# A change to a kernel

A Trainium2 kernel in Tile. Each change is traced through the code before it is run; then its result is given, and at the end why.

## The inputs

From the reference program:

~~~python
D_MODEL = 1024
BATCH = 1
SEQ = 512
DEPTH = 1
D_BRANCH = 512
N_BRANCHES = 3
EPS = 1e-6
GMLP_CHUNK = 128
GMLP_GROUPS = 4
GMLP_GDIM = D_BRANCH // GMLP_GROUPS
GLA_HEADS = 4
GLA_DK = D_BRANCH // 2 // GLA_HEADS
GLA_DV = D_BRANCH // GLA_HEADS
GLA_GATE_RANK = 16
GLA_GATE_TAU = 16.0
GLA_CHUNK = 64
DSA_HEADS = 4
DSA_HDIM = D_BRANCH // DSA_HEADS
DSA_IDX_HEADS = 4
DSA_IDX_DIM = 64
DSA_QBLOCK = 128
DSA_TOPK_MAX = 256
N_BUCKETS = 32
MAX_DISTANCE = 128
N_GROUPS = 4
EXPERTS_PER_GROUP = 4
N_EXPERTS = N_GROUPS * EXPERTS_PER_GROUP
D_EXPERT = 256
TOPK_IN_GROUP = 2
IN_SIZES = (
    D_BRANCH, D_BRANCH,
    GLA_HEADS * GLA_DK, GLA_HEADS * GLA_DK,
    GLA_HEADS * GLA_DV, GLA_HEADS * GLA_DV,
    GLA_GATE_RANK,
    DSA_HEADS * DSA_HDIM, DSA_HEADS * DSA_HDIM, DSA_HEADS * DSA_HDIM,
    DSA_IDX_HEADS * DSA_IDX_DIM, DSA_IDX_DIM, DSA_IDX_HEADS,
    N_BRANCHES * D_MODEL,
)
N_IN = sum(IN_SIZES)
N_META = 16
BLOCK_Q = 128
META_PAD = BLOCK_Q - N_META
def setup_inputs(seed=0):
    out = dict(first_inputs(seed))
    for name, value in second_inputs(seed + 1).items():
        if name != "x":
            out[name + "_2"] = value
    return out
def setup_inputs(seed=0):
    import zlib
    import numpy as np
    out = dict(_drawn_inputs(seed))
    spreads = {}
    factors = {'gmlp_ln_g': 4.503,
     'gmlp_ln_b': 22.964,
     'gmlp_b_s': 2.959,
     'gla_b_gate': 6.052,
     'gla_norm_g': 3.163,
     'dsa_qnorm_g': 8.0,
     'dsa_knorm_g': 8.0,
     'b_branch_gate': 4.775,
     'b_group': 51.369,
     'b_router': 44.499,
     'b_forget_2': 4.888,
     'g_ffn2_post_2': 3.684,
     'rel_bias': 4.629}
    for name, (base, spread) in spreads.items():
        noise = np.random.default_rng([zlib.crc32(name.encode()), seed]).standard_normal(out[name].shape)
        drawn = base * np.exp(spread * noise) if base else spread * noise
        out[name] = __import__('jax').numpy.asarray(drawn.astype(out[name].dtype))
    for name, factor in factors.items():
        out[name] = (out[name] * factor).astype(out[name].dtype)
    return out
~~~

## The kernel

This version passes the check below. Parts that the changes do not touch are left out, as marked.

~~~python
import math
from contextlib import ExitStack
import numpy as np
import concourse.bass as bass
import concourse.tile as tile
from concourse import mybir
from concourse._compat import with_exitstack
import concourse._compat as _compat
def _quiet(msg, *args, **kwargs):
    pass
_compat.warn_once_per_call_stack = _quiet
try:
    _compat.log.warn_once_per_call_stack = _quiet
    bass.log.warn_once_per_call_stack = _quiet
except Exception:
    pass
F32 = mybir.dt.float32
F32R = mybir.dt.float32r
I32 = mybir.dt.int32
AF = mybir.ActivationFunctionType
OP = mybir.AluOpType
AX = mybir.AxisListType
S = 512
D = 1024
KT = 8
EPS = 1e-6
NMETA = 16
L2 = S + NMETA
FF = 2816
FT = FF // 128
VEC = {}
def _vec_layout():
    pos = 0
    for name, n in (
        ("c", 8), ("b_mod", 48), ("g_norm1", 8), ("g_norm2", 8), ("gla_norm_g", 1),
        ("dsa_qnorm_g", 1), ("dsa_knorm_g", 1), ("b_branch_gate", 24),
        ("g_ffn1_pre_2", 8), ("g_ffn1_post_2", 8), ("g_mix_pre_2", 8), ("g_mix_post_2", 8),
        ("g_ffn2_pre_2", 8), ("g_ffn2_post_2", 8), ("conv_w_2", 12),
    ):
        VEC[name] = (pos, n)
        pos += n
    return pos
NVEC = _vec_layout()
def _fm(w):
    k, n = w.shape
    return w.reshape(k // 128, 128, n // 128, 128).transpose(2, 1, 0, 3).reshape(n // 128, 128, k)
def _tm(w):
    k = w.shape[0]
    return w.reshape(k // 256, 2, 128, 512).transpose(0, 2, 1, 3).reshape(k // 256, 128, 1024)
def _t5_buckets(n):
    d = np.arange(n)
    large = 16 + (np.log(np.maximum(d, 16).astype(np.float32) / np.float32(16))
                  / np.float32(math.log(8.0)) * np.float32(16)).astype(np.int32)
    return np.where(d < 16, d, np.minimum(large, 31))
# ... lines 55 to 109 left out
        w = f[f"w_ffn{i}_in_2"][0].reshape(8, 128, 2, FT, 128)
        o[f"wf{i}"] = np.ascontiguousarray(w.transpose(3, 2, 1, 0, 4).reshape(2 * FT, 128, 1024))
        w = f[f"w_ffn{i}_out_2"][0]
        o[f"wo{i}"] = np.ascontiguousarray(
            w.reshape(FT, 128, 8, 128).transpose(2, 1, 0, 3).reshape(8, 128, FF))
    q, k, v, fg, cb, cc, ci, ga, gc = np.split(
        f["w_in_2"][0], np.cumsum([512, 512, 512, 8, 512, 512, 512, 1024]).tolist(), axis=1)
    fp = np.zeros((D, 128), np.float32)
    fp[:, :8] = fg
    parts = [_fm(fp), _fm(q), _fm(k), _tm(v)]
    cc, ci, cb = _fm(cc), _fm(ci), _fm(cb)
    for j in range(4):
        parts += [cc[j:j + 1], ci[j:j + 1], cb[j:j + 1]]
    for b, g in ((f["w_conv_branch_2"][0], gc), (f["w_attn_branch_2"][0], ga)):
        b = b.reshape(4, 128, 4, 2, 128).transpose(2, 1, 3, 0, 4).reshape(4, 128, 1024)
        g = _fm(g)
        for j in range(4):
            parts.append(b[j:j + 1])
            parts.append(g[2 * j:2 * j + 2])
    parts.append(_fm(f["w_out_2"][0]))
    o["wb"] = np.concatenate(parts, 0)
    o["meta"] = np.ascontiguousarray(f["meta_tokens_2"].T.reshape(8, 128, NMETA).transpose(1, 0, 2))
    o["b_forget"] = f["b_forget_2"].reshape(8, 1)
    o["cm"], o["lv"] = _consts()
    return o
def _consts():
    cm = np.zeros((128, 4, 128), np.float32)
    p = np.arange(128)
    cm[p, 0, p] = 1.0
    cm[p, 1, 127 - p] = 1.0
    cm[:, 2, :] = (p[None, :] >= p[:, None])
    cm[:, 3, :] = np.where(p[None, :] <= p[:, None], 0.0, -1e30)
    lv = np.zeros((128, 8, 128), np.float32)
    for i in range(7):
        h = 64 >> i
        s, t = p[:, None] // h, p[None, :] // h
        lv[:, i, :] = ((s % 2 == 0) & (t == s + 1))
    lv[p, 7, p] = 1
    return cm, lv
AHEAD = 250
BEHIND = 600
FETCH = 600
SPLIT = 100
NEG = -3.0e38
TAKEN = -3.4e38
@with_exitstack
def kernel_body(ctx: ExitStack, tc: tile.TileContext, A, out, dbg=None):
    nc = tc.nc
    ve, sc, te, gp, sy = nc.vector, nc.scalar, nc.tensor, nc.gpsimd, nc.sync
    cst = ctx.enter_context(tc.tile_pool(name="cst", bufs=1))
    wst = ctx.enter_context(tc.tile_pool(name="wst", bufs=3))
    psp = ctx.enter_context(tc.tile_pool(name="psp", bufs=4, space=bass.MemoryType.PSUM))
    drp = ctx.enter_context(tc.tile_pool(name="drp", bufs=1, space=bass.MemoryType.DRAM))
    def acc():
        return psp.tile([128, 512], F32, tag="acc", name="acc")
    def aux():
        return psp.tile([128, 512], F32, tag="aux", name="aux", bufs=3)
    def dump(name, ap):
        if dbg is not None and name in dbg:
            sy.dma_start(dbg[name], ap)
    vec = cst.tile([128, NVEC + 5], F32, name="vec")
    sy.dma_start(vec, A["vec"])
    def V(name, i=0, n=1):
        p = VEC[name][0]
        return vec[:, p + i:p + i + n]
    cm = cst.tile([128, 4, 128], F32, name="cm")
    sy.dma_start(cm, A["cm"])
    ident, anti, upper, caus = (cm[:, i, :] for i in range(4))
    io4 = vec[:, NVEC:NVEC + 4]
    slot = vec[:, NVEC + 4:NVEC + 5]
    ones_d = cst.tile([128, 1], F32, name="ones_d")
    ve.memset(ones_d, 1.0 / D)
    ones_h = cst.tile([128, 1], F32, name="ones_h")
    ve.memset(ones_h, 1.0 / 128)
    ones_1 = cst.tile([128, 128], F32, name="ones_1")
    ve.memset(ones_1, 1.0)
    background = []
    def wload(src, n=1024):
        for _ in range(2):
            if background:
                background.pop(0)()
        with tc.high_priority(offset=AHEAD):
            raw = wst.tile([128, 1024], F32, tag="raw", name="raw", bufs=4)
            sy.dma_start(raw[:, :n], src)
            hi = wst.tile([128, 1024], F32R, tag="whi", name="whi")
            sc.activation(hi[:, :n], raw[:, :n], AF.Copy)
            lo = wst.tile([128, 1024], F32R, tag="wlo", name="wlo")
            ve.tensor_tensor(lo[:, :n], raw[:, :n], hi[:, :n].bitcast(F32), OP.subtract)
        return hi, lo
    def split(hi, lo, src):
        sc.activation(hi, src, AF.Copy)
        ve.tensor_tensor(lo, src, hi.bitcast(F32), OP.subtract)
    def mm3(ps, wh, wl, xh, xl, first, last):
        te.matmul(ps, wh, xh, start=first, stop=False)
        te.matmul(ps, wh, xl, start=False, stop=False)
        te.matmul(ps, wl, xh, start=False, stop=last)
    def lin_fm(src, xh, xl, k0=0, kt=KT):
        wh, wl = wload(src)
        ps = acc()
        for k in range(kt):
            c = slice((k0 + k) * 128, (k0 + k + 1) * 128)
            mm3(ps, wh[:, c], wl[:, c], xh[:, k, :], xl[:, k, :], k == 0, k == kt - 1)
        return ps
    def lin_tm(srcs, xh, xl):
        pss = [acc() for _ in range(4)]
        n = 2 * len(srcs)
        for i, src in enumerate(srcs):
            wh, wl = wload(src)
            for j in range(2):
                k = 2 * i + j
                c = slice(j * 512, (j + 1) * 512)
                for t in range(4):
                    r = slice(t * 128, (t + 1) * 128)
                    te.matmul(pss[t], xh[:, k, r], wh[:, c], start=k == 0, stop=False)
                    te.matmul(pss[t], xl[:, k, r], wh[:, c], start=False, stop=False)
                    te.matmul(pss[t], xh[:, k, r], wl[:, c], start=False, stop=k == n - 1)
        return pss
    wa = A["wa"]
    wpos = [0]
    def wnext(n=1, arr=None):
        arr = wa if arr is None else arr
        p = wpos[0]
        wpos[0] += n
        return arr[p] if n == 1 else [arr[p + i] for i in range(n)]
    res = ctx.enter_context(tc.tile_pool(name="res", bufs=1))
    wk = ctx.enter_context(tc.tile_pool(name="wk", bufs=4))
    b1x = ExitStack()
    b1 = b1x.enter_context(tc.tile_pool(name="b1", bufs=1))
    def rtile(name):
        return res.tile([128, KT, L2], F32, name=name, tag="x")[:, :, NMETA:]
    def w(n=512):
        return wk.tile([128, L2], F32, tag="w", name="w")[:, :n]
    def wd(n=512):
        return wk.tile([128, L2], F32, tag="wd", name="wd", bufs=4)[:, :n]
    def small(n, tag, bufs=2):
        return wk.tile([128, n], F32, tag=tag, name=tag, bufs=bufs)
    def s8(name, dt=F32):
        return b1.tile([128, 4, 512], dt, tag="s8", name=name, bufs=10)
    cact = cst.tile([128, 8], F32, name="cact")
# ... lines 249 to 251 left out
    mod = cst.tile([128, 48], F32, name="mod")
    def modulation(macc, i):
        for k in range(8):
            raw = wst.tile([128, 1024], F32, tag="raw", name="raw", bufs=4)
            sy.dma_start(raw, A["wmod"][i, k])
            if k == 0:
                ve.tensor_scalar(macc, raw, cact[:, k:k + 1], None, OP.mult)
            else:
                ve.scalar_tensor_tensor(macc, raw, cact[:, k:k + 1], macc, OP.mult, OP.add)
        ps = aux()
        for j in range(8):
            te.matmul(ps[:, j:j + 1], macc[:, j * 128:(j + 1) * 128], ones_1[:, 0:1], start=True, stop=True)
        ve.tensor_tensor(mod[:, i * 8:(i + 1) * 8], ps[:, :8], V("b_mod", i * 8, 8), OP.add)
    xt = rtile("xt")
    sy.dma_start(xt, A["xT"])
    def rsqrt_cols(dst, st, n, eps=EPS):
        x = small(16, "rq_x")[:, :n]
        t = small(16, "rq_t")[:, :n]
        ve.tensor_scalar(x, st, eps, None, OP.add)
        ve.tensor_scalar(t.bitcast(I32), x.bitcast(I32), 1, None, OP.logical_shift_right)
        ve.tensor_scalar(dst.bitcast(I32), t.bitcast(I32), -1.0, float(0x5F3759DF), OP.mult, OP.add)
        for _ in range(3):
            ve.tensor_tensor(t, dst, dst, OP.mult)
            ve.scalar_tensor_tensor(t, t, -0.5, x, OP.mult, OP.mult)
            ve.scalar_tensor_tensor(dst, t, 1.5, dst, OP.add, OP.mult)
    def sq_sum(st, src, col, first, last, w=w):
        sq = w()
        sc.activation(sq, src, AF.Square)
        for t in range(4):
            te.matmul(st[:, t:t + 1], sq[:, t * 128:(t + 1) * 128], col, start=first and t == 0,
                      stop=last and t == 3)
    def spread(cols, w=w):
        dg = w()
        for t in range(4):
            ve.tensor_scalar(dg[:, t * 128:(t + 1) * 128], ident, cols[:, t:t + 1], None, OP.mult)
        ps = aux()
        te.matmul(ps, ones_1, dg, start=True, stop=True)
        return ps
    def stat():
        return psp.tile([128, 16], F32, tag="st", name="st", bufs=1)
    hh = b1.tile([128, KT, S], F32R, name="hh", tag="hh")
    hl = b1.tile([128, KT, S], F32R, name="hl", tag="hl")
    def mod_norm(xt, hh, hl, g, sh, scl, each=None):
# ... lines 295 to 300 left out
        av = cst.tile([128, 8], F32, name="av" + g)
# ... lines 302 to 309 left out
    for i in (1, 0):
        modulation(b1.tile([128, 1024], F32, tag="t4a", name="macc"), i)
# ... lines 312 to 319 left out
    iw = b1.tile([128, 4, 4], F32, name="iw")
    pw = aux()
    for t in range(4):
        te.matmul(pw[:, t * 4:t * 4 + 4], misc[96:100, t * 128:(t + 1) * 128], ident[96:100, 96:100],
                  start=True, stop=True)
    ve.tensor_copy(iw, pw[:, :16].rearrange("p (a b) -> p a b", a=4))
    gw2 = wd(256)
# ... lines 327 to 329 left out
    lgate = b1.tile([128, 4, 256], F32, tag="t4b", name="lgate")
    for t in range(4):
        pz = aux()
        te.matmul(pz[:, :256], misc[64:80, t * 128:(t + 1) * 128], gw2[64:80, :], start=True, stop=True)
        ve.tensor_tensor(lgate[:, t, :], pz[:, :256], gbg, OP.add)
    rb = cst.tile([32, 4], F32, name="rb")
# ... lines 336 to 338 left out
    pl = aux()
    te.matmul(pl[0:4, :384], rb, bkt[0:32, 0:384], start=True, stop=True)
    line = w()
    ve.tensor_copy(line[0:4, 0:384], pl[0:4, :384])
    linedr = drp.tile([4, 384], F32, name="linedr")
    sy.dma_start(linedr, line[0:4, 0:384])
    dtp = b1.tile([128, 4, 256], F32, tag="t4a", name="dtp")
    for h in range(4):
# ... lines 347 to 349 left out
        pd = aux()
        te.matmul(pd[:, :256], anti, hank[:, 0:256], start=True, stop=True)
        ve.tensor_copy(dtp[:, h, :], pd[:, :256])
    masks = [caus]
    for i in range(1, 4):
        n = (i + 1) * 128
        score = b1.tile([128, 512], F32, tag="mk", name="score", bufs=3)
        for h in range(4):
            b = 64 * (h % 2)
            pr = aux()
            te.matmul(pr[:, :n], iq[b:b + 64, h // 2, i * 128:n], ik[b:b + 64, :n], start=True, stop=True)
            r = wd()
            sc.activation(r[:, :n], pr[:, :n], AF.Relu)
            if h == 0:
                ve.tensor_scalar(score[:, :n], r[:, :n], iw[:, i, h:h + 1], None, OP.mult)
            else:
                ve.scalar_tensor_tensor(score[:, :n], r[:, :n], iw[:, i, h:h + 1], score[:, :n],
                                        OP.mult, OP.add)
        gp.affine_select(out=score[:, i * 128:n], in_=score[:, i * 128:n], compare_op=OP.is_ge,
                         fill=NEG, base=0, pattern=[[-1, 128]], channel_multiplier=1)
        m8 = small(8, "m8")
        with tc.high_priority(offset=-BEHIND):
            for _ in range(16):
                ve.max(out=m8, in_=score[:, :n])
# ... lines 374 to 395 left out
    for i in range(4):
        n = (i + 1) * 128
        py = psp.tile([128, 512], F32, tag="st", name="py", bufs=1)
        for h in range(4):
            pl = aux()
            te.matmul(pl[:, :n], q8[:, h, i * 128:n], k8[:, h, :n], start=True, stop=True)
            lg = wd()
            ve.scalar_tensor_tensor(lg[:, :n], pl[:, :n], 128 ** -0.5, masks[i][:, :n], OP.mult, OP.add)
            a = max(n - 256, 0)
            ve.tensor_tensor(lg[:, a:n], lg[:, a:n], dtp[:, h, 256 - (n - a):], OP.add)
            mx = small(1, "mx")
            ve.tensor_reduce(mx, lg[:, :n], AX.X, OP.max, negate=True)
            sm = small(1, "sm")
            sc.activation(lg[:, :n], lg[:, :n], AF.Exp, bias=mx, accum_out=sm)
# ... lines 410 to 421 left out
    def bg_piece(i, n, k):
        raw, macc = bg[:, k % 3, :], bg[:, 3, :]
        sy.dma_start(raw, A["wmod"][i, k][:, n * 512:(n + 1) * 512])
        if k == 0:
            ve.tensor_scalar(macc, raw, cact[:, k:k + 1], None, OP.mult)
        else:
            ve.scalar_tensor_tensor(macc, raw, cact[:, k:k + 1], macc, OP.mult, OP.add)
        if k == 7:
            ps = aux()
            for j in range(4):
                te.matmul(ps[:, j:j + 1], macc[:, j * 128:(j + 1) * 128], ones_1[:, 0:1], start=True, stop=True)
            m = i * 8 + n * 4
            ve.tensor_tensor(mod[:, m:m + 4], ps[:, :4], V("b_mod", m, 4), OP.add)
    for i in (2, 4, 3, 5):
        for n in range(2):
            for k in range(8):
                background.append(lambda i=i, n=n, k=k: bg_piece(i, n, k))
    def gelu2(dst, ps):
        t = w()
        sc.activation(t, ps, AF.Square)
        ve.tensor_scalar(t, t, 0.044715, 1.0, OP.mult, OP.add)
        ve.tensor_tensor(t, t, ps, OP.mult)
        sc.activation(t, t, AF.Tanh, scale=math.sqrt(2.0 / math.pi))
        ve.scalar_tensor_tensor(dst, t, 1.0, ps, OP.add, OP.mult)
# ... lines 446 to 454 left out
    rc = small(16, "rc")
    rsqrt_cols(rc[:, 0:4], mv.rearrange("p (t two) -> p t two", two=2)[:, :, 1], 4, 4 * EPS)
    gl = s8("gl")
    sy.dma_start(gl[:, 0, :], A["gmlp_ln"][0:1, :].to_broadcast([128, 512]))
# ... lines 459 to 469 left out
    for g in range(4):
        ps = aux()
        for c in range(4):
            te.matmul(ps[:, c * 128:(c + 1) * 128], uv[:, 4 + c, g * 128:(g + 1) * 128],
                      gl[:, 3, g * 128:(g + 1) * 128], start=True, stop=True)
        y = w()
        ve.tensor_tensor(y.rearrange("p (c t) -> p c t", c=4), ps.rearrange("p (c t) -> p c t", c=4),
# ... lines 477 to 479 left out
    lv = cst.tile([128, 8, 128], mybir.dt.uint8, name="lv")
    lvf = wst.tile([128, 1024], F32, tag="raw", name="lvf", bufs=4)
# ... lines 482 to 484 left out
    for i in range(4):
        ps = lin_fm(wnext(), hh, hl)
        sc.activation(gqk[:, i, :], ps, AF.Copy, scale=0.125 if i < 2 else 1.0)
    sr = s8("sr")
    for i in range(4):
# ... lines 490 to 496 left out
    bbh = cst.tile([128, 24], F32, name="bbh")
    ve.tensor_scalar(bbh, V("b_branch_gate", 0, 24), 0.5, None, OP.mult)
    merged = rtile("merged")
    def branch(n, yh, yl, fin=None):
        for j in range(4):
            bh, bl = wload(wnext())
            for i in range(2):
# ... lines 504 to 506 left out
                sc.activation(th, pg, AF.Tanh, bias=bbh[:, n * 8 + m:n * 8 + m + 1], scale=0.5)
                pu = acc()
                for k in range(4):
                    c = slice((i * 4 + k) * 128, (i * 4 + k + 1) * 128)
                    mm3(pu, bh[:, c], bl[:, c], yh[:, k, :], yl[:, k, :], k == 0, k == 3)
                if n == 0:
                    ve.scalar_tensor_tensor(merged[:, m, :], th, 1.0, pu, OP.add, OP.mult)
                else:
                    ve.scalar_tensor_tensor(th, th, 1.0, pu, OP.add, OP.mult)
                    ve.tensor_tensor(merged[:, m, :], merged[:, m, :], th, OP.add)
# ... lines 517 to 527 left out
    for ti in range(2):
        ps = aux()
        for c in range(4):
            te.matmul(ps[:, c * 128:(c + 1) * 128], lgate[:, c, ti * 128:(ti + 1) * 128], upper,
                      start=True, stop=True)
        sc.activation(bcum[:, ti, :], ps, AF.Copy)
    T16 = 1.0 / 16
    kt = b1.tile([128, 4, 256], F32, tag="t4b", name="kt")
    eb = b1.tile([128, 2, 4], F32, name="eb")
    am = s8("am")
    gp.memset(am, 0.0)
    for ti in range(2):
# ... lines 540 to 555 left out
        for lev in range(8):
            if lev < 7:
                h = 64 >> lev
                z = wd()
                z4, b4, q4, k4 = (t.rearrange("p (n two h) -> p n two h", two=2, h=h) for t in (z, b, q, k))
                mid = b4[:, :, 0, h - 1:h].to_broadcast([128, 256 // h, h])
                ve.tensor_tensor(z4[:, :, 0, :], mid, b4[:, :, 0, :], OP.subtract)
# ... lines 563 to 566 left out
                zk = zq = z
            else:
                zk, zq = k, q
            for hd in range(2):
                r = slice(64 * hd, 64 * hd + 64)
                ps = aux()
                for c in range(4):
                    cc = slice(c * 128, (c + 1) * 128)
                    te.matmul(ps[:, cc], zk[r, cc], zq[r, cc], start=True, stop=True)
                ve.copy_predicated(am[:, 2 * ti + hd, :].rearrange("p (c t) -> p c t", c=4),
                                   lv[:, lev, None, :].to_broadcast([128, 4, 128]),
                                   ps.rearrange("p (c t) -> p c t", c=4))
    states = [None]
    for c in range(3):
        ps = aux()
        for hd in range(4):
            te.matmul(ps[64 * (hd % 2):64 * (hd % 2) + 64, (hd // 2) * 128:(hd // 2 + 1) * 128],
                      kt[:, c, hd * 64:(hd + 1) * 64], gv[:, c, hd * 128:(hd + 1) * 128],
                      start=True, stop=True)
        sn = b1.tile([128, 2, 128], F32, name="state", tag="state", bufs=3)
        if c == 0:
            ve.tensor_copy(sn, ps[:, :256].rearrange("p (a d) -> p a d", a=2))
        else:
            for ti in range(2):
                ve.scalar_tensor_tensor(sn[:, ti, :], states[c][:, ti, :], eb[:, ti, c:c + 1],
# ... lines 592 to 594 left out
    gng = cst.tile([128, 1], F32, name="gng")
    ve.tensor_scalar(gng, V("gla_norm_g"), 0.5, None, OP.mult)
    for hd in range(4):
        ps = aux()
        r = slice(64 * (hd % 2), 64 * (hd % 2) + 64)
        for c in range(4):
            cc = slice(c * 128, (c + 1) * 128)
            te.matmul(ps[:, cc], gv[:, c, hd * 128:(hd + 1) * 128], am[:, hd, cc], start=True, stop=c == 0)
            if c:
                te.matmul(ps[:, cc], states[c][r, hd // 2, :], qh[r, hd // 2, cc], start=False, stop=True)
        st = stat()
        sq_sum(st, ps, ones_h, True, True, wd)
        o = wd()
        ve.scalar_tensor_tensor(o, ps, gng, sr[:, hd, :], OP.mult, OP.mult)
# ... lines 609 to 622 left out
    SLOTS = 640 + 256
    disp = drp.tile([SLOTS, 1028], F32, name="disp")
    outr = drp.tile([SLOTS, 1024], F32, name="outr")
    mox = ExitStack()
    mo = mox.enter_context(tc.tile_pool(name="mo", bufs=1))
    def big(name, dt=F32R):
        return mo.tile([128, 4, 1024], dt, tag="big", name=name, bufs=4)
    def hrow():
        return mo.tile([128, 1028], F32, tag="ht", name="ht", bufs=2)
    def mt(name, *shape):
        return mo.tile([128, *shape], F32, name=name)
# ... lines 634 to 637 left out
    hres = res.tile([128, KT, L2], F32, name="hres", tag="x")
# ... lines 639 to 646 left out
    before = mt("before", 128)
    ve.tensor_tensor(before, upper, ident, OP.subtract)
    a2 = cst.tile([128, 8], F32, name="a2")
# ... lines 650 to 655 left out
    hall = mo.tile([128, 4, 1028], F32, name="hall")
    prt = psp.tile([128, 96], F32, tag="st", name="prt", bufs=1)
    tot = w()
    for m in range(KT):
# ... lines 660 to 663 left out
        if m == 0:
            sc.activation(tot, xm, AF.Square)
        else:
            sc.activation(sq, xm, AF.Square)
            if m < KT - 1:
                ve.tensor_tensor(tot, tot, sq, OP.add)
        for t in range(4):
            te.matmul(prt[:, t * 20:t * 20 + 20], xm[:, t * 128:(t + 1) * 128], wra[:, m, :],
                      start=m == 0 and t == 0, stop=False)
        for s_, f in ((tot, m == KT - 2), (sq, m == KT - 1)):
            for t in range(4 if f else 0):
                te.matmul(prt[:, 80 + t:81 + t], s_[:, t * 128:(t + 1) * 128], ones_d, start=False,
                          stop=m == KT - 1 and t == 3)
        pt = aux()
        for t in range(4):
# ... lines 679 to 711 left out
        return m
    goh = mt("goh", 4, 4)
    gm = first_of(lg[:, :, 0:4], goh, "g", 4)
    pp = aux()
    gflat = goh.rearrange("p t g -> p (t g)")
    te.matmul(pp[:, 0:16], ones_1, gflat, start=True, stop=True)
    te.matmul(pp[:, 16:32], before, gflat, start=True, stop=True)
    cp = mt("cp", 8, 4)
    ve.tensor_copy(cp, pp[:, 0:32].rearrange("p (t g) -> p t g", t=8))
    for t in range(1, 4):
        ve.tensor_tensor(cp[:, 4 + t, :], cp[:, 4 + t, :], cp[:, t - 1, :], OP.add)
        ve.tensor_tensor(cp[:, t, :], cp[:, t, :], cp[:, t - 1, :], OP.add)
    cnt, pos = cp[:, 3, :], cp[:, 4:8, :]
    moh, t4 = mt("moh", 4), mt("t4", 4)
    def dot4(dst, a, b):
        ve.tensor_tensor(t4, a, b, OP.mult)
        ve.tensor_reduce(dst, t4, AX.X, OP.add)
    b44 = lambda v: v[:, None, :].to_broadcast([128, 4, 4])
    key, km = mt("key", 4), mt("km", 1)
    ve.scalar_tensor_tensor(key, cnt, 4.0, io4, OP.mult, OP.subtract)
    ve.tensor_reduce(km, key, AX.X, OP.max)
    ve.tensor_scalar(moh, key, km, None, OP.is_equal)
    gidx = mt("gidx", 1)
    dot4(gidx, moh, io4)
    tabi = mo.tile([128, 8], I32, name="tabi")
    tab0 = mo.tile([128, 1], I32, name="tab0")
    ve.tensor_scalar(tab0, gidx, 24.0, None, OP.mult)
    gmm, pid = mt("gmm", 4, 4), mt("pid", 4)
    ve.tensor_tensor(gmm, goh, b44(moh), OP.mult)
    ve.scalar_tensor_tensor(gmm, pos, -4096.0, gmm, OP.add, OP.mult)
    ve.tensor_reduce(pid, gmm, AX.X, OP.add)
    ptk = [wd(256).bitcast(F32R) for _ in range(4)]
    for t in range(4):
        ve.tensor_scalar(ptk[t], io, pid[:, t:t + 1], None, OP.is_equal)
    rcb = w()
    for t in range(4):
        ve.tensor_scalar(rcb[:, t * 128:(t + 1) * 128], ones_1, rc4[:, t:t + 1], None, OP.mult)
    WHY = "the index of a group times its pieces, from a one-hot row"
    SPE = [mybir.EngineType.SP]
    def group_of(ap):
        return nc.values_load(ap, engines=SPE, min_val=0, max_val=72, skip_runtime_bounds_check_because=WHY)
    xd = big("xd").rearrange("p (h a) (b s) -> p h (a b) s", h=2, b=4)
    rawa = big("rawa", F32)
    NROW = 3
    CYC = ["a0", "a1", "a2", "a3"] + ["raw"] * 4 + ["b0", "b1", "b2", "b3"] + ["row"] * NROW
    npc = [0]
    rawb = [None]
    def wraw(src):
        tag = CYC[npc[0] % len(CYC)]
        npc[0] += 1
        if tag == "raw":
            raw = wst.tile([128, 1024], F32, tag=tag, name="raw", bufs=4)
        elif tag == "row":
            raw = mo.tile([128, 1024], F32, tag=tag, name="raw", bufs=NROW)
        else:
            if rawb[0] is None and tag[0] == "b":
                rawb[0] = big("rawb", F32)
            raw = (rawa if tag[0] == "a" else rawb[0])[:, int(tag[1]), :]
        with tc.high_priority(offset=FETCH):
            sy.dma_start(raw, src)
        return raw
    def wsplit(raw):
        with tc.high_priority(offset=SPLIT):
            hi = wst.tile([128, 1024], F32R, tag="whi", name="whi")
            lo = wst.tile([128, 1024], F32R, tag="wlo", name="wlo")
            split(hi, lo, raw)
        return hi, lo
    def piece(g, e, i):
        return A["we"][bass.ds(g + (e * 6 + i), 1)].rearrange("o p c -> (o p) c")
    g0 = group_of(tab0[0:1, 0:1])
    early = [wraw(piece(g0, 0, i)) for i in range(4)]
    ps = aux()
    for t in range(4):
        te.matmul(ps[:, 0:256], rcb[:, t * 128:(t + 1) * 128], ptk[t].bitcast(F32), start=t == 0, stop=t == 3)
    rcrow = w(256)
    sc.activation(rcrow, ps[:, 0:256], AF.Copy)
    for k in range(KT):
        ps = acc()[:, 0:256]
        c = slice(k * 128, (k + 1) * 128)
        for t in range(4):
            te.matmul(ps, xth[:, t, c], ptk[t], start=t == 0, stop=False)
            te.matmul(ps, xtl[:, t, c], ptk[t], start=False, stop=t == 3)
        xn = w(256)
        ve.scalar_tensor_tensor(xn, ps, a2[:, k:k + 1], rcrow, OP.mult, OP.mult)
        sc.activation(xd[:, 0, k, :], xn, AF.Identity, bias=sh2[:, k:k + 1])
        ve.scalar_tensor_tensor(xd[:, 1, k, :], xn, sh2[:, k:k + 1], xd[:, 0, k, :].bitcast(F32), OP.add, OP.subtract)
    tab = mt("tab", 8)
# ... lines 799 to 830 left out
    ve.tensor_reduce(tab[:, 6:7], nov, AX.X, OP.add)
    ve.tensor_copy(tabi[:, 0:7], tab[:, 0:7])
    lt, df = mt("lt", 4, 4), mt("df", 4)
    ve.tensor_tensor(df, base, osl, OP.subtract)
# ... lines 835 to 841 left out
    plci = mo.tile([128, 4], I32, name="plci")
# ... lines 843 to 861 left out
    sc.activation(w2, w2, AF.Exp)
    ve.tensor_scalar(w1, w2, 1.0, None, OP.add)
    ve.reciprocal(w1, w1)
    ve.scalar_tensor_tensor(w1, w1, 0.5, pg, OP.mult, OP.mult)
    ve.tensor_tensor(w2, w2, w1, OP.mult)
    ve.tensor_tensor(o1, o1, w1.to_broadcast([128, 4, 4]), OP.mult)
    ve.tensor_tensor(o2, o2, w2.to_broadcast([128, 4, 4]), OP.mult)
    ve.tensor_tensor(o1, o1, o2, OP.add)
    rows = [mo.tile([128, 1024], F32, tag="row", name=n, bufs=NROW) for n in ("ra2", "rsh2")]
    for cols, r in zip((a2, sh2), rows):
        for n in range(2):
            sc.activation(r[:, n * 512:(n + 1) * 512], spread(cols[:, n * 4:n * 4 + 4]), AF.Copy)
    sct = []
    ve.tensor_copy(hall[:, :, 1024:1028], o1)
    for t in range(4):
        h = hall[:, t, 0:1024]
        ve.scalar_tensor_tensor(h, h, rc4[:, t:t + 1], rows[0], OP.mult, OP.mult)
        ve.tensor_tensor(h, h, rows[1], OP.add)
        sct.append(gp.indirect_dma_start(
            out=disp, out_offset=bass.IndirectOffsetOnAxis(ap=plci[:, t:t + 1], axis=0),
            in_=hall[:, t, :], in_offset=None))
        for u in range(t):
            tc.declare_no_dep(sct[t].ins, sct[u].ins, reason="places are distinct")
    pcb = aux()
    for s in range(2):
        for t in range(4):
            te.matmul(pcb[:, s * 4:s * 4 + 4], ptk[t][:, s * 128:(s + 1) * 128].bitcast(F32), o1[:, t, :],
                      start=t == 0, stop=t == 3)
    cb0 = mt("cb0", 2, 4)
    ve.tensor_copy(cb0, pcb[:, 0:8].rearrange("p (s e) -> p s e", s=2))
    def load_tile(r0):
        xj = hrow()
        gp.dma_start(xj, disp[r0:r0 + 128, :])
        cb = mo.tile([128, 4], F32, tag="cb", name="cb", bufs=3)
        ve.tensor_copy(cb, xj[:, 1024:1028])
        xx = mo.tile([128, 2, KT, 128], F32R, tag="xx", name="xx", bufs=2)
        xh, xl = xx[:, 0], xx[:, 1]
        for n in range(2):
            pt = aux()
            for j in range(4):
                te.transpose(pt[:, j * 128:(j + 1) * 128], xj[:, n * 512 + j * 128:n * 512 + (j + 1) * 128], ident)
            split(xh[:, 4 * n:4 * n + 4, :], xl[:, 4 * n:4 * n + 4, :], pt.rearrange("p (k t) -> p k t", k=4))
        return xh, xl, cb
    def gate_up(raws, tiles, e):
        banks = [aux() for _ in tiles]
        for i, raw in enumerate(raws):
            wh, wl = wsplit(raw() if callable(raw) else raw)
            for j in range(2):
                k = 2 * i + j
                c = slice(j * 512, (j + 1) * 512)
                for ps, (xh, xl, _) in zip(banks, tiles):
                    te.matmul(ps, xh[:, k, :], wh[:, c], start=k == 0, stop=False)
                    te.matmul(ps, xl[:, k, :], wh[:, c], start=False, stop=False)
                    te.matmul(ps, xh[:, k, :], wl[:, c], start=False, stop=k == 7)
        acts = []
        for ps, (_, _, cb) in zip(banks, tiles):
            a = w(256)
            sc.activation(a, ps[:, 0:256], AF.Tanh, scale=0.5)
            ve.scalar_tensor_tensor(a, a, 1.0, ps[:, 0:256], OP.add, OP.mult)
            ve.scalar_tensor_tensor(a, a, cb[:, e:e + 1], ps[:, 256:512], OP.mult, OP.mult)
            acts.append(a)
        return acts
    def down(raws, acts, outs, e):
        parts = []
        for a in acts:
            pt = psp.tile([128, 256], F32, tag="st", name="pat", bufs=1)
            for j in range(2):
                te.transpose(pt[:, j * 128:(j + 1) * 128], a[:, j * 128:(j + 1) * 128], ident)
            ah = mo.tile([128, 2, 128], F32R, tag="ah", name="eah", bufs=2)
            al = mo.tile([128, 2, 128], F32R, tag="al", name="eal", bufs=2)
            split(ah, al, pt.rearrange("p (k t) -> p k t", k=2))
            parts.append((ah, al))
        for k, raw in enumerate(raws):
            wh, wl = wsplit(raw())
            for (ah, al), po in zip(parts, outs):
                for n in range(2):
                    c = slice(n * 512, (n + 1) * 512)
                    f, l = e == 0 and k == 0, e == 3 and k == 1
                    te.matmul(po[n], ah[:, k, :], wh[:, c], start=f, stop=False)
                    te.matmul(po[n], al[:, k, :], wh[:, c], start=False, stop=False)
                    te.matmul(po[n], ah[:, k, :], wl[:, c], start=False, stop=l)
    def store(po, r0):
        ot = hrow()
        for n in range(2):
            sc.activation(ot[:, n * 512:(n + 1) * 512], po[n], AF.Copy)
        sc.dma_start(outr[r0:r0 + 128, :], ot[:, 0:1024])
    def further(j):
        g = group_of(tabi[0:1, 4 + j:5 + j])
        t = load_tile(640 + 128 * j)
        po = [acc(), acc()]
        def rw(e, i):
            raw = wst.tile([128, 1024], F32, tag="raw", name="raw", bufs=4)
            sy.dma_start(raw, piece(g, e, i))
            return raw
        for e in range(4):
            acts = gate_up([lambda i=i: rw(e, i) for i in range(4)], [t], e)
            down([lambda i=i: rw(e, 4 + i) for i in range(2)], acts, [po], e)
        store(po, 640 + 128 * j)
    nover = nc.values_load(tabi[0:1, 6:7], min_val=0, max_val=2,
                           skip_runtime_bounds_check_because="at most two tiles can remain")
    with tc.If(nover > 0):
        further(0)
        with tc.If(nover > 1):
            further(1)
    gs = [g0, None, None, None]
    tiles = [[(xd[:, 0, :, s * 128:(s + 1) * 128], xd[:, 1, :, s * 128:(s + 1) * 128], cb0[:, s, :])
              for s in range(2)], None, None, None]
    outs = [None] * 4
    pend = None
    yts = []
    for p in range(4):
        for e in range(4):
            if e == 0 and p:
                gs[p] = group_of(tabi[0:1, p:p + 1])
            raws = early if p == e == 0 else [lambda i=i: wraw(piece(gs[p], e, i)) for i in range(4)]
            acts = gate_up(raws, tiles[p], e)
            if pend:
                pend()
            if e == 1 and p < 3:
                tiles[p + 1] = [load_tile(256 + 128 * p)]
            def pend(p=p, e=e, acts=acts):
                if e == 0:
                    outs[p] = [[acc(), acc()] for _ in tiles[p]]
                down([lambda i=i: wraw(piece(gs[p], e, 4 + i)) for i in range(2)], acts, outs[p], e)
                if e == 3 and p < 3:
                    for j, po in enumerate(outs[p]):
                        store(po, 128 * j if p == 0 else 128 + 128 * p)
            if p == 3 and e == 1:
                for t in range(4):
                    yts.append(hall[:, t, :])
                    gp.indirect_dma_start(out=hall[:, t, 0:1024], out_offset=None, in_=outr,
                                          in_offset=bass.IndirectOffsetOnAxis(ap=plci[:, t:t + 1], axis=0))
                plast = wd().bitcast(F32R)
                ve.tensor_scalar(plast, spread(plc), slot, None, OP.is_equal)
    banks = {}
    def back(k):
        ps = banks[k] = acc() if k < 2 else aux()
        for t in range(4):
            te.matmul(ps[:, t * 128:(t + 1) * 128], yts[t][:, k * 128:(k + 1) * 128], ident,
                      start=t == 0, stop=False)
    for k in range(5):
        back(k)
    pend()
    xx = mo.tile([128, 2, 1024], F32R, tag="xx", name="oo", bufs=2)
    oh, ol = xx[:, 0], xx[:, 1]
    for n in range(2):
        c = slice(n * 512, (n + 1) * 512)
        split(oh[:, c], ol[:, c], outs[3][0][n])
    def x2(k):
        if k not in banks:
            back(k)
        ps, c = banks[k], slice(k * 128, (k + 1) * 128)
        te.matmul(ps, oh[:, c], plast, start=False, stop=False)
        te.matmul(ps, ol[:, c], plast, start=False, stop=True)
        ve.scalar_tensor_tensor(x1[:, k, :], ps, mod[:, 40 + k:41 + k], x1[:, k, :], OP.mult, OP.add)
    for k in range(KT):
        x2(k)
    mox.close()
    dump("x2", x1)
    toks = [(16, 144), (144, 272), (272, 400), (400, 528), (0, 16)]
    def halves(n):
        return [(0, 264), (264, 528)] if n == L2 else [(0, n)]
    def lin2(outs, xh, xl, n, m=128):
        hs = halves(n)
        pss = [[acc() for _ in hs] for _ in outs]
        nk = sum(k for _, k in outs[0])
        k0 = 0
# ... lines 1029 to 1039 left out
    def sq2(tot, src, k):
        if k == 0:
            sc.activation(tot, src, AF.Square)
        else:
            sq = w(tot.shape[1])
            sc.activation(sq, src, AF.Square)
            ve.tensor_tensor(tot, tot, sq, OP.add)
    def rstd2(tot, n, eps=EPS):
        st = stat()
        ts = toks if n == L2 else [(a - 16, b - 16) for a, b in toks[:4]]
        for t, (a, b) in enumerate(ts):
            a2_ = min(a, n - 128)
# ... lines 1052 to 1059 left out
        for a, b in halves(n):
            ps = aux()
            te.matmul(ps[:, 0:b - a], ones_1, dg[:, a:b], start=True, stop=True)
            out.append((ps, (a, b)))
        return rc, out
    def pre_norm(h, g, uh, ul, n, pool):
        tot = w(n)
        for k in range(KT):
            sc.activation(uh[:, k, :], h[:, k, :], AF.Copy, scale=V(g, k))
            ve.scalar_tensor_tensor(ul[:, k, :], h[:, k, :], V(g, k), uh[:, k, :].bitcast(F32), OP.mult, OP.subtract)
            sq2(tot, h[:, k, :], k)
        rc, rs = rstd2(tot, n)
        row = pool.tile([128, n], F32, name="rsrow", tag="rsrow")
        for ps, (a, b) in rs:
            sc.activation(row[:, a:b], ps[:, 0:b - a], AF.Copy)
        return rc, row
    def post_norm(h, y, tot, g, n, eps):
        _, rs = rstd2(tot, n, eps)
        for k in range(KT):
            t = w(n)
            for ps, (a, b) in rs:
                ve.scalar_tensor_tensor(t[:, a:b], y[:, k, a:b], g[:, k:k + 1], ps[:, 0:b - a], OP.mult, OP.mult)
            ve.tensor_tensor(h[:, k, :], h[:, k, :], t, OP.add)
    def ffn(i, h, n):
        gh = cst.tile([128, 8], F32, name=f"gh{i}")
        ve.tensor_scalar(gh, V(f"g_ffn{i}_post_2", 0, 8), 0.5, None, OP.mult)
        with tc.tile_pool(name=f"ffn{i}", bufs=1) as fp:
            uh = fp.tile([128, KT, n], F32R, name="uh")
            ul = fp.tile([128, KT, n], F32R, name="ul")
            _, rs = pre_norm(h, f"g_ffn{i}_pre_2", uh, ul, n, fp)
            ah = fp.tile([128, FT, n], F32R, name="fah")
            al = fp.tile([128, FT, n], F32R, name="fal")
            for j in range(FT):
                wf = A[f"wf{i}"]
                if j == 0:
                    pa, pb = lin2([[(wf[2 * j], 8)], [(wf[2 * j + 1], 8)]], uh, ul, n)
                else:
                    (pa,) = lin2([[(wf[2 * j], 8)]], uh, ul, n)
                t, t2 = w(n), w(n)
# ... lines 1099 to 1108 left out
            y = fp.tile([128, KT, n], F32, name="fy", tag="uh")
# ... lines 1110 to 1121 left out
    with tc.tile_pool(name="at", bufs=1) as at:
        uh = at.tile([128, KT, L2], F32R, name="auh", tag="uh")
        ul = at.tile([128, KT, L2], F32R, name="aul", tag="ul")
        rc, rs = pre_norm(hres, "g_mix_pre_2", uh, ul, L2, at)
        rr = rs[:, NMETA:]
        def wb1():
            return [(wnext(1, wb), 8)]
        rh, rl = uh[:, :, NMETA:], ul[:, :, NMETA:]
        bf = cst.tile([8, 1], F32, name="bf")
# ... lines 1131 to 1142 left out
        nF = at.tile([8, L2], F32, name="nF")
        ve.tensor_tensor_scan(nF, one8[0:8], fn_[0:8], 0.0, OP.mult, OP.add)
        q8 = at.tile([128, 4, S], F32, name="aq")
# ... lines 1146 to 1148 left out
        k8 = at.tile([128, 4, L2], F32, name="ak")
# ... lines 1150 to 1153 left out
        v8 = at.tile([128, 5, 512], F32, name="av8")
        pss = [acc() for _ in range(4)] + [aux()]
        for i, src in enumerate(wnext(4, wb)):
            wh, wl = wload(src)
            for j in range(2):
                k = 2 * i + j
                c = slice(j * 512, (j + 1) * 512)
                for ps, (a, b) in zip(pss, toks):
                    o = ps[0:b - a, :]
                    te.matmul(o, uh[:, k, a:b], wh[:, c], start=k == 0, stop=False)
                    te.matmul(o, ul[:, k, a:b], wh[:, c], start=False, stop=False)
                    te.matmul(o, uh[:, k, a:b], wl[:, c], start=False, stop=k == 7)
        for t, (ps, (a, b)) in enumerate(zip(pss, toks)):
            sc.activation(v8[0:b - a, t, :], ps[0:b - a, :], AF.Copy, scale=rc[0:b - a, t:t + 1])
        yh = at.tile([128, 4, S], F32R, name="yah2")
        yl = at.tile([128, 4, S], F32R, name="yal2")
        for h in range(8):
            r = slice(64 * (h % 2), 64 * (h % 2) + 64)
            se = at.tile([8, 128], F32, name="se2", tag="se2", bufs=2)
            ve.tensor_copy(se, ident[0:8, h:h + 1].to_broadcast([8, 128]))
            fr = at.tile([128, L2], F32, name="fr", tag="fr", bufs=2)
            for a, b in ((0, 264), (264, 528)):
                ps = aux()
                te.matmul(ps[:, 0:264], se, nF[:, a:b], start=True, stop=True)
                sc.activation(fr[:, a:b], ps[:, 0:264], AF.Copy)
            py = psp.tile([128, 512], F32, tag="st", name="py", bufs=1)
            for i in range(4):
                n = NMETA + (i + 1) * 128
                qi = q8[r, h // 2, i * 128:(i + 1) * 128]
                lg = wd(L2)
                for a, b in ([(0, n)] if n <= 512 else [(0, 264), (264, 528)]):
                    ps = aux()
                    te.matmul(ps[:, 0:b - a], qi, k8[r, h // 2, a:b], start=True, stop=True)
                    ve.scalar_tensor_tensor(lg[:, a:b], ps[:, 0:b - a], 0.125, fr[:, a:b], OP.mult, OP.add)
                ve.tensor_tensor(lg[:, n - 128:n], lg[:, n - 128:n], caus, OP.add)
                mx = small(1, "mx")
                ve.tensor_reduce(mx, lg[:, :n], AX.X, OP.max, negate=True)
                sm = small(1, "sm")
                sc.activation(lg[:, :n], lg[:, :n], AF.Exp, bias=mx, accum_out=sm)
# ... lines 1193 to 1201 left out
                ptm = at.tile([16, 128], F32, name="ptm", tag="ptm", bufs=2)
                ve.tensor_copy(ptm, pm[0:16, 0:128])
                o = py[r, i * 128:(i + 1) * 128]
                vc = slice(h * 64, (h + 1) * 64)
                te.matmul(o, v8[0:16, 4, vc], ptm, start=True, stop=False)
                for j in range(i + 1):
                    te.matmul(o, v8[:, j, vc], pts[:, j * 128:(j + 1) * 128], start=False, stop=j == i)
            split(yh[r, h // 2, :], yl[r, h // 2, :], py[r, :])
        dump("yattn", yh.bitcast(F32))
        ch = at.tile([128, 4, S], F32R, name="ych2")
        cl = at.tile([128, 4, S], F32R, name="ycl2")
# ... lines 1213 to 1227 left out
        mg = at.tile([128, KT, S], F32, name="mg2", tag="mg")
        for n, (xh, xl) in enumerate(((ch, cl), (yh, yl))):
            for j in range(4):
                bh, bl = wload(wnext(1, wb))
                for i in range(2):
# ... lines 1233 to 1236 left out
                    sc.activation(th, th, AF.Tanh, scale=0.5)
                    pu = acc()
                    for k in range(4):
                        c = slice((i * 4 + k) * 128, (i * 4 + k + 1) * 128)
                        mm3(pu, bh[:, c], bl[:, c], xh[:, k, :], xl[:, k, :], k == 0, k == 3)
                    if n == 0:
                        ve.scalar_tensor_tensor(mg[:, m, :], th, 1.0, pu, OP.add, OP.mult)
                    else:
                        ve.scalar_tensor_tensor(th, th, 1.0, pu, OP.add, OP.mult)
                        ve.tensor_tensor(mg[:, m, :], mg[:, m, :], th, OP.add)
        mh = at.tile([128, KT, S], F32R, name="mh2", tag="uh")
        ml = at.tile([128, KT, S], F32R, name="ml2", tag="ul")
        for k in range(KT):
            split(mh[:, k, :], ml[:, k, :], mg[:, k, :])
        y = at.tile([128, KT, S], F32, name="my2", tag="mg")
# ... lines 1252 to 1260 left out
def kernel(**inputs):
    import concourse.bacc as bacc
    from concourse.bass_utils import run_bass_kernel_spmd
    arrays = _prep(inputs)
    nc = bacc.Bacc("TRN2", target_bir_lowering=False, num_devices=1)
    feeds, aps = {}, {}
    for name, a in arrays.items():
        a = np.ascontiguousarray(a)
        feeds[f"in_{name}_dram"] = a
        aps[name] = nc.dram_tensor(f"in_{name}_dram", a.shape, mybir.dt.from_np(a.dtype),
                                   kind="ExternalInput").ap()
    out = nc.dram_tensor("out_0_dram", (128, KT, S), F32, kind="ExternalOutput").ap()
    with tile.TileContext(nc) as tc:
        kernel_body(tc, aps, out)
    r = run_bass_kernel_spmd(nc, [feeds], core_ids=[0])
# ... lines 1276 to 1278 left out
~~~

## The check

Each version is built for the chip and then run in the instruction-level simulator with its race detector on. The run must end, and the outputs must be finite and agree with the reference within bounds. A version can fail by a data race, a semaphore race, a deadlock, NaN or inf, wrong values, a read of memory that it has not written, or a refusal by the build. The simulator fills memory that was never written with NaN and refuses most reads of bytes that still belong to an earlier tile. Tile gives a tile its slot at its first write; tiles of one tag take their slots in the order in which the code first writes them, while other ready work may be reordered; a deadlock over slots is found when the kernel is built.

## Change 1, to the kernel above

~~~diff
--- before.py
+++ after.py
@@ -150,6 +150,7 @@
 BEHIND = 600
 FETCH = 600
 SPLIT = 100
+WHEN = (0, 2)
 NEG = -3.0e38
 TAKEN = -3.4e38
 @with_exitstack
@@ -752,7 +753,7 @@
         return nc.values_load(ap, engines=SPE, min_val=0, max_val=72, skip_runtime_bounds_check_because=WHY)
     xd = big("xd").rearrange("p (h a) (b s) -> p h (a b) s", h=2, b=4)
     rawa = big("rawa", F32)
-    NROW = 3
+    NROW = 2
     CYC = ["a0", "a1", "a2", "a3"] + ["raw"] * 4 + ["b0", "b1", "b2", "b3"] + ["row"] * NROW
     npc = [0]
     rawb = [None]
@@ -902,7 +903,7 @@
                 te.transpose(pt[:, j * 128:(j + 1) * 128], xj[:, n * 512 + j * 128:n * 512 + (j + 1) * 128], ident)
             split(xh[:, 4 * n:4 * n + 4, :], xl[:, 4 * n:4 * n + 4, :], pt.rearrange("p (k t) -> p k t", k=4))
         return xh, xl, cb
-    def gate_up(raws, tiles, e):
+    def gate_up(raws, tiles, e, spare=False):
         banks = [aux() for _ in tiles]
         for i, raw in enumerate(raws):
             wh, wl = wsplit(raw() if callable(raw) else raw)
@@ -915,7 +916,7 @@
                     te.matmul(ps, xh[:, k, :], wl[:, c], start=False, stop=k == 7)
         acts = []
         for ps, (_, _, cb) in zip(banks, tiles):
-            a = w(256)
+            a = w(256) if spare else mo.tile([128, 256], F32, tag="act", name="act", bufs=4)
             sc.activation(a, ps[:, 0:256], AF.Tanh, scale=0.5)
             ve.scalar_tensor_tensor(a, a, 1.0, ps[:, 0:256], OP.add, OP.mult)
             ve.scalar_tensor_tensor(a, a, cb[:, e:e + 1], ps[:, 256:512], OP.mult, OP.mult)
@@ -948,21 +949,15 @@
     def further(j):
         g = group_of(tabi[0:1, 4 + j:5 + j])
         t = load_tile(640 + 128 * j)
-        po = [acc(), acc()]
+        po = [aux(), aux()]
         def rw(e, i):
             raw = wst.tile([128, 1024], F32, tag="raw", name="raw", bufs=4)
             sy.dma_start(raw, piece(g, e, i))
             return raw
         for e in range(4):
-            acts = gate_up([lambda i=i: rw(e, i) for i in range(4)], [t], e)
+            acts = gate_up([lambda i=i: rw(e, i) for i in range(4)], [t], e, True)
             down([lambda i=i: rw(e, 4 + i) for i in range(2)], acts, [po], e)
         store(po, 640 + 128 * j)
-    nover = nc.values_load(tabi[0:1, 6:7], min_val=0, max_val=2,
-                           skip_runtime_bounds_check_because="at most two tiles can remain")
-    with tc.If(nover > 0):
-        further(0)
-        with tc.If(nover > 1):
-            further(1)
     gs = [g0, None, None, None]
     tiles = [[(xd[:, 0, :, s * 128:(s + 1) * 128], xd[:, 1, :, s * 128:(s + 1) * 128], cb0[:, s, :])
               for s in range(2)], None, None, None]
@@ -971,13 +966,20 @@
     yts = []
     for p in range(4):
         for e in range(4):
+            if (p, e) == WHEN:
+                nover = nc.values_load(tabi[0:1, 6:7], min_val=0, max_val=2,
+                                       skip_runtime_bounds_check_because="at most two tiles can remain")
+                with tc.If(nover > 0):
+                    further(0)
+                    with tc.If(nover > 1):
+                        further(1)
             if e == 0 and p:
                 gs[p] = group_of(tabi[0:1, p:p + 1])
             raws = early if p == e == 0 else [lambda i=i: wraw(piece(gs[p], e, i)) for i in range(4)]
             acts = gate_up(raws, tiles[p], e)
             if pend:
                 pend()
-            if e == 1 and p < 3:
+            if e == 2 and p < 3:
                 tiles[p + 1] = [load_tile(256 + 128 * p)]
             def pend(p=p, e=e, acts=acts):
                 if e == 0:
~~~

### Trace

1. Hunks in order.
- H1: adds `WHEN = (0, 2)`, a build-time constant.
- H2: `NROW` 3→2. SBUF tag "row" gets 2 slots of 4096 B; `CYC` goes from 15 entries to 14.
- H3: `gate_up` gains `spare`.
- H4: `a` comes from new tag "act" in `mo` ([128,256] fp32, bufs=4), or from tag "w" when `spare`.
- H5: in `further`, `po` moves from PSUM tag "acc" (4 slots) to "aux" (3 slots); `gate_up` gets `True`; the `If` block leaves its place before the loop.
- H6: the `If` block is placed at p=0, e=2; `load_tile` moves from e==1 to e==2 (tags "ht", "cb", "xx", "aux").

2. SBUF space. "row" loses 4096 B per partition; "act" adds 4 × 256 × 4 = 4096 B. The net change is 0 bytes. PSUM stays at 4 acc + 3 aux + 1 st = 8 banks.

3. Tag "row" with 2 slots. `rows` takes both ("ra2", "rsh2", `bufs=NROW`). Their last readers are the `hall` operations before the scatters. In `CYC`, indices 0-3 are `early`, (0,0) has no `pend`, (0,1) gate takes 4-7 ("raw"), down(0,0) takes 8,9, (0,2) gate takes 10,11,12,13, so the first "row" loads are 12 and 13. They wait for the `hall` operations, which need no weight piece. Each piece is consumed at once by `wsplit(raw())`, so no "row" tile is held across another "row" allocation. No cycle forms. Index 14 wraps to "a0", a rewrite of `rawa[:, 0, :]` after the `split` read of `early[0]` in the same tile, which Tile tracks.

4. Tag "big", bufs=4. `rawb` is first written at index 8, in down(0,0) during (0,1), before the `If`, as an outside tile. `further` uses `rw` and never `wraw`, so it touches neither `rawa`, `rawb` nor `npc`. The allocation of `xth`/`xtl` is in lines left out.

5. What is live when the `If` at (0,2) is entered?
- (0,0): gate_up gives two "act" tiles, A0 and A1.
- (0,1): gate_up gives A2 and A3. `pend()` for e=0 runs `outs[0] = [[acc(), acc()] for _ in tiles[0]]`, which takes all four acc slots, and down consumes A0 and A1.
- At entry: four acc banks hold open groups, and A2, A3 wait for down(0,1), which follows the `If`.
- aux: the banks of gate_up(0,1) were last read by `scalar_tensor_tensor(a, a, cb..., ps[:, 256:512]...)` before the `If`, so three are free. st is free after the `split` in `down`.
An `acc()` inside the block would starve, but `further` now has none: `load_tile`, `gate_up` and `po` use aux, `down` uses st.

6. aux slots inside `further(0)`, in order of first write.
- `load_tile`: pt(n=0) and pt(n=1), each released after its `split`.
- gate_up e=0: bank G0, released after the activations.
- down e=0: `po[0]`, `po[1]` first written with `start=f`, held until `store`. Two slots held.
- gate_up e=1: G1 takes the third. e=2: G2 waits for G1, whose readers depend on its own matmuls, on `cb` and on a "w" slot. e=3 likewise.
- `store` reads both `po` and frees them. `further(1)` repeats this with three free.
The peak is 2 + 1 = 3, equal to `bufs=3`. `po` is created early in the code but takes slots at first write, after `load_tile`.

7. Do the open acc groups survive the matmuls in the block? The Trainium skill, page PSUM, states that a starting matmul clears written-bits only in the bank of its output, and warns that of two groups open in the same bank and quadrant that both start, the first loses its sums. The block's `start` matmuls and transposes land in aux and st banks, each tile padded to its own bank. The bits of the four acc banks stay set, and down(0,1) with `f` false adds onto e=0's sums. Each `po[n]` has one start, at `e == 0 and k == 0`.

8. SBUF tags in the block. "w" (4 slots): `a = w(256)` is written, then consumed by the transposes of the same e. Outside w tiles `rcb`, `rcrow`, `xn`, `tot` and the `spread` tiles have their printed readers before the loop; the held A2, A3 are now in "act". Readers in lines 679-711 and 799-861 are left out but precede the loop. "raw", "whi", "wlo", "ah", "al": every outside tile is consumed before the block. "xx" (2), "ht" (2), "cb" (3): because `load_tile` moved to e==2, after the block, no outside tile of these tags is live; `tiles[0]` uses `xd` and `cb0`.

9. Tag "act" in the main loop. At (0,1) four are live, equal to `bufs=4`. At (0,2) the two new tiles take the slots of A0 and A1, freed by down(0,0). (0,3) takes those of A2 and A3, freed by down(0,1) in (0,2). At (1,0) one new tile joins two held: 3. At (3,3) one is held until the final `pend()`. Every `a` is fully written by `sc.activation(a, ps[:, 0:256], AF.Tanh...)` before its reads; ScalarE reading PSUM and writing fp32 SBUF is legal, and each following VectorE operation has one PSUM input.

10. `load_tile` at e==2. p=0 loads rows 256, p=1 rows 384, p=2 rows 512; `tiles[p+1]` is first used at (p+1,0), two trips later. "xx": tiles[1] and tiles[2] are both live at (1,2); at (2,2) tiles[3] takes the slot of tiles[1], last read at (1,3). `oo` takes that of tiles[2]. "ht": the two stores of p=0 come in `pend` at (1,0), after `xj` of (0,2) was transposed; loads and stores alternate from there, at most 2 live. aux at (0,2): two gate banks and two `pt` in sequence, each short-lived.

11. DRAM ordering. `disp` rows 640.. are read by `gp.dma_start(xj, disp[...])` after the four scatters into the `disp` tile, which are still written earlier in the code; Tile orders the read behind them. `outr` rows 640 and 768 are written by `store` at (0,2), before the gathers at (3,1), and are disjoint from rows 0-639. The Trainium skill, page DMA, warns that one queue does not order DMAs; the order here comes from the tracked `outr` tile, not from the queue.

12. `nover`. `tabi[:, 0:7]` is written by `ve.tensor_copy(tabi[:, 0:7], tab[:, 0:7])` before the loop. `g0` is an SP register loaded before the block and used after it, while `g` in `further` is a separate load. The removed block took only its own waits along, and they reappear at the new place. Its PE neighbours are down(0,0) before and gate_up(0,2) after; the block is scheduled as one unit between them. When `nover` is 0 the block is skipped and nothing outside reads its tiles.

13. Weighing. No certain fault was found. The riskiest new access is the aux use in `further` with all acc slots held: `po = [aux(), aux()]` plus one gate bank fills exactly `bufs=3`, and `banks = [aux() for _ in tiles]` with the single tile `[t]` closes it. The second risk is held activations across the block, closed by the "act" tag with `bufs=4`. A slot deadlock found at build remains the most likely failure if one exists, but the counts give none. The version is expected to pass.

Verdict before the run: it passes the check (chance of passing: 80 in 100).

### Result

The version passed the check.

## Why change 1 passed

A near version deadlocked:

~~~text
DeadlockException: Deadlock detected!
Tile w_5274 (needed by I-5200, BassTileConditionalBlock from kernel.py::972) is waiting for a slot of tag 'w' (without tag= or offset=, a tile's tag is its name) of pool 'wk' (bufs=4); only 2 of that tag's slots are held (by w_5132, w_5136), but this control-flow block can't start until as many are free as its body uses.
If the tiles on a line above must be live at the same time, raise bufs= for their tag or give some of them another tag.
  line 1275, in kernel: with tile.TileContext(nc) as tc:
~~~

From that version to this one:

~~~diff
--- before.py
+++ after.py
@@ -754,5 +754,5 @@
     xd = big("xd").rearrange("p (h a) (b s) -> p h (a b) s", h=2, b=4)
     rawa = big("rawa", F32)
-    NROW = 3
+    NROW = 2
     CYC = ["a0", "a1", "a2", "a3"] + ["raw"] * 4 + ["b0", "b1", "b2", "b3"] + ["row"] * NROW
     npc = [0]
@@ -904,5 +904,5 @@
             split(xh[:, 4 * n:4 * n + 4, :], xl[:, 4 * n:4 * n + 4, :], pt.rearrange("p (k t) -> p k t", k=4))
         return xh, xl, cb
-    def gate_up(raws, tiles, e):
+    def gate_up(raws, tiles, e, spare=False):
         banks = [aux() for _ in tiles]
         for i, raw in enumerate(raws):
@@ -917,5 +917,5 @@
         acts = []
         for ps, (_, _, cb) in zip(banks, tiles):
-            a = w(256)
+            a = w(256) if spare else mo.tile([128, 256], F32, tag="act", name="act", bufs=4)
             sc.activation(a, ps[:, 0:256], AF.Tanh, scale=0.5)
             ve.scalar_tensor_tensor(a, a, 1.0, ps[:, 0:256], OP.add, OP.mult)
@@ -950,5 +950,5 @@
         g = group_of(tabi[0:1, 4 + j:5 + j])
         t = load_tile(640 + 128 * j)
-        po = [acc(), acc()]
+        po = [aux(), aux()]
         def rw(e, i):
             raw = wst.tile([128, 1024], F32, tag="raw", name="raw", bufs=4)
@@ -956,5 +956,5 @@
             return raw
         for e in range(4):
-            acts = gate_up([lambda i=i: rw(e, i) for i in range(4)], [t], e)
+            acts = gate_up([lambda i=i: rw(e, i) for i in range(4)], [t], e, True)
             down([lambda i=i: rw(e, 4 + i) for i in range(2)], acts, [po], e)
         store(po, 640 + 128 * j)
~~~

The rule comes from the message: an `If` block cannot start until as many slots of a tag are free as its body uses. Tiles that are held across the block and released only after it therefore block it when they leave too few slots free.

At p=0, e=2 the two activations from `gate_up` at e=1 are live. Their reader, `down` inside `pend()`, comes after the block. In the near version `a = w(256)` put them in tag "w", leaving 2 of 4 slots free, while each `further` call creates four "w" tiles. The message names two holders, `w_5132` and `w_5136`, and `w_5274` waited. The two holders match those two activations: the diff moves no other tile out of "w", leaves the block's use of "w" unchanged, and the build then passes. The build found this deadlock, so no program resulted. The earlier kernel was safe because its `If` stood before the loop, with no activation held.

The line that keeps it right is `a = w(256) if spare else mo.tile([128, 256], F32, tag="act", name="act", bufs=4)`. Held activations go to "act", at most 4 live. Only `further` passes `True`, so among the activations "w" serves the block alone.

The near version also kept `po = [acc(), acc()]` while `outs[0]` held all four "acc" slots. That is likely a second deadlock, which the message does not name (not run). This version lacks it: `po = [aux(), aux()]` finds all three "aux" slots free at entry.

On a chip. No chip run of this version is shown, and a pass in the simulator leaves that open.

The trace in hindsight. One clause of step 8 is false as written: not every `spread` tile has its reader before the loop, since `spread(plc)` runs inside it at p=3, e=1. That is after the block, so the count at entry stands. Steps 5 and 8 decided it: they listed what is live at entry and found the held activations in "act" rather than "w". Step 6 counted a peak of 2 + 1 = 3 inside the block, whereas the message's rule asks what is free at entry; step 5 had already shown three free. Step 13 put "aux" ahead of the held activations, yet the near version stopped on "w". The "acc" starvation of step 5 is absent from the passing version. Steps 4 and 8 rested partly on left-out lines, and step 11 on Tile's tracking of `disp` and `outr`. The pass settles the slot doubt of step 13.

To carry over. When a `tc.If` block moves into a pipelined loop, list for each tag its body uses the outside tiles live at entry whose readers come after the block. The slots left free must cover what the body uses of the tag, or be all of that tag's slots, as for "aux" here.
